# A change to a kernel

A Trainium2 kernel in raw Bass. Each change is traced through the code before it is run; then its result is given, and at the end why.

## The inputs

From the reference program:

~~~python
D_MODEL = 1024
BATCH = 1
SEQ = 512
DEPTH = 2
MLA_HEADS = 8
MLA_Q_LORA = 256
MLA_KV_LORA = 128
MLA_NOPE = 64
MLA_ROPE = 32
MLA_V = 64
SWA_HEADS = 8
SWA_KV_HEADS = 2
SWA_HEAD_DIM = 64
SWA_WINDOW = 128
SB_HEADS = 8
SB_HEAD_DIM = 64
D_FF = 4 * D_MODEL
BLOCK = 128
ROPE_THETA = 10000.0
EPS = 1e-6
N_BRANCHES = 3
MIX_A = MLA_HEADS * MLA_V
MIX_B = SWA_HEADS * SWA_HEAD_DIM
MIX_C = SB_HEADS * SB_HEAD_DIM
SPLIT_SIZES = (
    MLA_Q_LORA, MLA_KV_LORA, MLA_ROPE,
    SWA_HEADS * SWA_HEAD_DIM, SWA_KV_HEADS * SWA_HEAD_DIM, SWA_KV_HEADS * SWA_HEAD_DIM,
    SB_HEADS * SB_HEAD_DIM, SB_HEADS * SB_HEAD_DIM, SB_HEADS * SB_HEAD_DIM,
    N_BRANCHES * D_MODEL,
)
IN_WIDTH = sum(SPLIT_SIZES)
SPLIT_POINTS = [int(v) for v in np.cumsum(SPLIT_SIZES)[:-1]]
kernel_name = "hybrid_mla_swa_sinks_stickbreak_gated"
_drawn_inputs = setup_inputs
def setup_inputs(seed: int = 0) -> dict:
    key = jax.random.key(seed)
    ks = jax.random.split(key, 24)
    f32 = jnp.float32
    def dense(k, fan_in, fan_out):
        return jax.random.normal(k, (DEPTH, fan_in, fan_out), f32) * fan_in ** -0.5
    def gain(k, n):
        return 1.0 + 0.05 * jax.random.normal(k, (DEPTH, n), f32)
    x = jax.random.normal(ks[0], (BATCH, SEQ, D_MODEL), f32)
    start = jax.random.randint(ks[1], (BATCH, 1), 0, 1024, dtype=jnp.int32)
    positions = start + jnp.arange(SEQ, dtype=jnp.int32)[None, :]
    return {
        "x": x,
        "positions": positions,
        "g_mix_pre": gain(ks[2], D_MODEL),
        "w_in": dense(ks[3], D_MODEL, IN_WIDTH),
        "b_gate": 0.02 * jax.random.normal(ks[4], (DEPTH, N_BRANCHES * D_MODEL), f32),
        "g_q_lat": gain(ks[5], MLA_Q_LORA),
        "g_kv_lat": gain(ks[6], MLA_KV_LORA),
        "w_uq": dense(ks[7], MLA_Q_LORA, MLA_HEADS * (MLA_NOPE + MLA_ROPE)),
        "w_ukv": dense(ks[8], MLA_KV_LORA, MLA_HEADS * (MLA_NOPE + MLA_V)),
        "swa_sinks": 0.5 * jax.random.normal(ks[9], (DEPTH, SWA_HEADS), f32),
        "w_o_mla": dense(ks[10], MIX_A, D_MODEL),
        "w_o_swa": dense(ks[11], MIX_B, D_MODEL),
        "w_o_sb": dense(ks[12], MIX_C, D_MODEL),
        "w_out": dense(ks[13], D_MODEL, D_MODEL),
        "g_mix_post": gain(ks[14], D_MODEL),
        "g_mlp_pre": gain(ks[15], D_MODEL),
        "w_up": dense(ks[16], D_MODEL, D_FF),
        "w_down": dense(ks[17], D_FF, D_MODEL),
        "g_mlp_post": gain(ks[18], D_MODEL),
    }
def setup_inputs(seed=0):
    import zlib
    import numpy as np
    out = dict(_drawn_inputs(seed))
    spreads = {}
    factors = {'b_gate': 7.508, 'g_q_lat': 5.988, 'g_kv_lat': 3.084, 'swa_sinks': 7.632}
    for name, (base, spread) in spreads.items():
        noise = np.random.default_rng([zlib.crc32(name.encode()), seed]).standard_normal(out[name].shape)
        drawn = base * np.exp(spread * noise) if base else spread * noise
        out[name] = __import__('jax').numpy.asarray(drawn.astype(out[name].dtype))
    for name, factor in factors.items():
        out[name] = (out[name] * factor).astype(out[name].dtype)
    return out
~~~

## The kernel

This version passes the check below. Parts that the changes do not touch are left out, as marked.

~~~python
from contextlib import ExitStack
import concourse.bass as bass
import numpy as np
from concourse import mybir
ALU = mybir.AluOpType
ACT = mybir.ActivationFunctionType
F32 = mybir.dt.float32
F32R = mybir.dt.float32r
I32 = mybir.dt.int32
P = 128
DEPTH, D, SEQ = 2, 1024, 512
HEADS, HEAD = 8, 64
ROPE_DIM, Q_LORA, KV_LORA = 32, 256, 128
D_FF = 4096
# ... lines 15 to 18 left out
KT = D // P
NB = SEQ // P
PAIRS = HEADS // 2
CH = KT * P
GROUPS = D_FF // D
RING = 4
HALF = 5
ALL, HALF_A, HALF_B = slice(0, SEQ), slice(0, SEQ // 2), slice(SEQ // 2, SEQ)
HALVES = (HALF_A, HALF_B)
def order():
# ... lines 29 to 47 left out
    for p in range(PAIRS):
        more = p + 1 < PAIRS
        seq += own("stick", p + 1, 0) if more else own("gate", 2, 0)
        seq += turned("stick", 0, 2) if p == 0 else []
        seq += own("stick", p + 1, 1) if more else own("gate", 2, 1)
        seq += (own("stick_vt", p + 1) if more else own("gate", 2, 2)) + own("gate", 1, 2 * p)
        seq += (turned("stick", p + 1, 2) if more else own("gate", 2, 3)) + own("gate", 1, 2 * p + 1)
# ... lines 55 to 57 left out
    def halved(*name):
        return [e for t in range(HALF) for e in own(*name, t)] \
            + [((*name, t, h), (*name, t)) for h in range(2) for t in range(HALF, KT)]
    seq += halved("out")
    seq += [e for t in range(KT) for e in own("up", 0, t)]
    for g in range(GROUPS):
        if g + 1 < GROUPS:
            seq += [e for t in range(KT) for e in own("up", g + 1, t)]
        seq += [e for t in range(KT) for e in own("down", g, t)] if g + 1 < GROUPS else halved("down", g)
    return seq
ORDER = order()
T = {tile: k for k, (tile, _) in enumerate(ORDER)}
TILES = len(T)
C = {}
for _, _chunk in ORDER:
    if _chunk and _chunk not in C:
# ... lines 74 to 79 stand in the diff
FIRST = [(0, 1), (1, 2), (2, 4), (4, 8)]
APART = [("mla_k", 0)] + [("mla_v", j) for j in range(NB - 1)]
G = {tile: k for k, tile in enumerate(tile for tile in T if tile not in SIDE + APART)}
V_PRE, V_GATE, V_Q, V_KV, V_POST, V_MPRE, V_MPOST, V_SINK = 0, 8, 32, 34, 35, 43, 51, 59
VECS = V_SINK + HEADS
# ... lines 85 to 101 left out
POST, MPRE, MPOST = range(3)
# ... lines 103 to 110 left out
        self.sem, self.per, self.now = sem, per, now
    def __call__(self, n):
        return self.sem, self.per * self.now[0] + n
def trunk(nc, A_x, A_pos, A_w, A_vec, A_const, A_trig, A_first, out):
    x_spill = nc.dram_tensor("x_spill", (P, KT, SEQ), F32).ap()
    now = [0]
    with ExitStack() as ctx:
        at = [nc.sbuf_base + (-nc.sbuf_base) % 32]
        def place(name, shape, dt, offset=None):
            size = int(np.prod(shape[1:])) * 4
            if offset is None:
                offset = at[0]
                at[0] += size + (-size) % 32
            return nc.alloc_sbuf_tensor_at(name, shape, dt, offset=offset)
        def sem(name):
            return ctx.enter_context(nc.semaphore(name))
        h_hi, h_lo = (place(n, [P, KT, SEQ], F32R) for n in ("h_hi", "h_lo"))
        ring = at[0]
        raw = place("raw", [P, RING, CH], F32)
        w_lo = place("w_lo", [P, RING, CH], F32R, ring)
        w_hi = place("w_hi", [P, RING, CH], F32R)
# ... lines 132 to 134 left out
        vec_all = place("vec_all", [P, DEPTH * VECS], F32)
# ... lines 136 to 138 left out
        b_less = place("b_less", [P, DEPTH * KT], F32)
        def vec(i, rows=slice(0, P), layer=None):
            col = (now[0] if layer is None else layer) * VECS + i
            return vec_all[rows, col:col + 1]
        def less_b(i):
            col = now[0] * KT + i
            return b_less[:, col:col + 1]
        r1 = at[0]
# ... lines 147 to 152 stand in the diff
        y = place("y", [P, KT, SEQ], F32, r1 + 32768)
        r2 = at[0]
        at[0] += 36864
        x_home = at[0]
        x = place("x", [P, KT, SEQ], F32)
# ... lines 158 to 220 left out
        ra = place("ra", [P, SEQ], F32, r1 + 16384 + 6144)
        rb = place("rb", [P, SEQ], F32, r1 + 16384 + 8192)
        rp_hi = place("rp_hi", [P, SEQ], F32R, r1 + 16384 + 10240)
        rp_lo = place("rp_lo", [P, SEQ], F32R, r1 + 16384 + 12288)
        tables = [place(f"tt{i}", [P, SEQ], F32, r1 + 16384 + (10240, 12288, 2048)[i]) for i in range(3)]
        cos_r, sin_r = cf[:, 1, :], cf[:, 2, :]
        COS, SIN, QPE = (tab[:, i, :] for i in range(3))
        mqf = place("mqf", [P, SEQ], F32, r1 + 16384 + 14336)
# ... lines 229 to 239 left out
        ones_set, warmed = sem("ones_set"), sem("array_warmed")
        const_set = sem("const_set")
        angle_set = sem("angle_set")
        stored = sem("stored")
# ... lines 244 to 249 stand in the diff
        whi = signal("w_hi_ready", CHUNKS)
        wlo = signal("w_lo_ready", CHUNKS)
        full = signal("tile_full", TILES)
        side_free = signal("side_free", 2)
# ... lines 254 to 267 left out
        hlo = signal("h_lo_ready", 32)
        scaled_y = signal("scaled_y", 32)
        res = signal("residual", 32)
# ... lines 271 to 343 left out
        def cols_of(t, h):
            return HALVES[h] if t >= HALF else ALL
        def square_of(j, t, h):
            return (t, ALL) if j == MPRE else (t + h * (KT - HALF), cols_of(t, h))
# ... lines 348 to 351 left out
        def slot(name):
            if name in SIDE:
                return 2, 2 * now[0] + SIDE.index(name)
# ... lines 355 to 363 left out
            return (bank[5], bank[7], pv_bank, tile_bank(("mla_v", NB - 1)))[j]
        def freed(name):
            b, n = slot(name)
            return (free + [side_free.sem])[b], n + 1
# ... lines 368 to 374 stand in the diff
        def vt_at(p):
            return vt[1][:, :] if p else cf[:, 0, :]
        def gated_at(b, t):
            return gate2[:, t, :] if b == 2 and t < 4 else gate[:, t % 2, :]
# ... lines 379 to 382 left out
        with nc.Block() as block:
            @block.sync
            def _(sp):
                sp.dma_start(vec_all[:, :], A_vec).then_inc(vec_loaded, 16)
                for t in range(KT):
                    sp.dma_start(x[:, t, :], A_x[:, t, :]).then_inc(x_loaded[t], 16)
                for gc in range(3, DEPTH * CHUNKS):
# ... lines 390 to 398 stand in the diff
                        if t == 0:
                            sp.wait_ge(*full(T["o", 1, KT - 1] + 1))
# ... lines 401 to 408 stand in the diff
                    sp.dma_start(out[:, t, HALF_A], x[:, t, HALF_A]).then_inc(stored, 16)
                for t in range(KT):
                    sp.wait_ge(*res(3 * KT + t + 1))
                    sp.dma_start(out[:, t, HALF_B], x[:, t, HALF_B]).then_inc(stored, 16)
                sp.wait_ge(stored, 2 * 16 * KT)
            @block.tensor
            def _(pe):
                def three(o, pairs, start=True, last=True, mm=None):
                    n = len(pairs)
                    for i, ((a, al), (b, bl)) in enumerate(pairs):
                        for j, (s, m) in enumerate(((a, b), (a, bl), (al, b))):
# ... lines 420 to 424 left out
                def column_sums(to, parts):
                    for i, part in enumerate(parts):
# ... lines 427 to 432 left out
                def norm_sum(j, h=0):
                    e, cols = square_of(j, KT - 1, h)
                    pe.wait_ge(*summed(SUMMED_AT[j] + gathered(e - 1)))
                    pe.matmul(sum_bank(h)[:, cols], cst[:, ONE, :].bitcast(F32), acc[:, cols], start=True, stop=False)
                    pe.wait_ge(*squared(SQUARED_AT[j] + e + 1))
                    pe.matmul(sum_bank(h)[:, cols], cst[:, ONE, :].bitcast(F32), sq[:, e % 2, cols], start=False, stop=True)\
                      .then_inc(sum_all.sem, 1)
                def keep_warm(n):
                    for _ in range(n):
                        pe.matmul(bank[2][:, :], cst[:, ONE, :], cst[:, 0:4, :], start=True, stop=True,
                                  skip_group_check=True)
                def take_bank(name):
# ... lines 445 to 454 stand in the diff
                    take_bank(name)
                    for t in range(KT):
                        if ready:
                            pe.wait_ge(*ready[0](ready[1] + t + 1))
# ... lines 459 to 462 left out
                    mm.then_inc(full.sem, 1)
                def halved(name, hi, lo, j, ready=None):
                    for t, h, one in tiles_of(*name):
                        tile(one, hi, lo, ready if t == 0 else None,
                             (lambda: norm_sum(j)) if (t, h) == (HALF, 1) else None, cols_of(t, h))
                def three_halves(names, ready, j):
                    def piece(name, t, h):
                        cols = HALVES[h]
# ... lines 471 to 500 stand in the diff
                        if t in (0, 1, 2, 4):
                            pe.wait_ge(first_lo, (0, 1, 2, 4).index(t) + 1)
                        for name in names:
                            mm = three(tile_bank(name)[:, :], [(weight(C[name], t), (h_hi[:, t, :], h_lo[:, t, :]))],
                                       start=t == 0, last=t == KT - 1)
                            if t == KT - 1:
                                mm.then_inc(full.sem, 1)
                def turn(name, of_name, src):
                    pe.wait_ge(*freed(of_name))
                    take_bank(name)
                    for j in range(NB):
                        tok = slice(j * P, (j + 1) * P)
                        mm = pe.matmul(tile_bank(name)[:, tok], src[:, tok], cst[:, IDENT, :].bitcast(F32), start=j == 0,
                                       stop=True, skip_group_check=True)
                    mm.then_inc(full.sem, 1)
                def out_tile(b, t):
                    c, name = C["o", b, t // 2], ("o", b, t)
                    pe.wait_ge(*wlo(c + 1))
                    take_bank(name)
                    three(tile_bank(name)[:, :], [(weight(c, 4 * (t % 2) + q), (o_hi[b % 2][:, q, :], o_lo[b % 2][:, q, :]))
                                                  for q in range(PAIRS)]).then_inc(full.sem, 1)
# ... lines 522 to 557 left out
                def mla_q(h):
                    c = C["mla", h]
                    pe.wait_ge(*wlo(c + 1))
                    pe.wait_ge(*lat_l(2))
                    take_bank(("mla_q", h))
                    three(tile_bank(("mla_q", h))[:, :], [(weight(c, t), (cqn_hi[:, t, :], cqn_lo[:, t, :]))
                                                          for t in range(2)]).then_inc(full.sem, 1)
                    if h % 2 == 0:
# ... lines 566 to 569 left out
                        three(k_bank(h)[:, :], [(weight(c, 2), (ckn_hi[:, :], ckn_lo[:, :]))])\
                            .then_inc(full.sem, 1)
                def mla_v(j):
                    c, name = C["mla_v",], ("mla_v", j)
                    s, tok = chunk_at(c), slice(j * P, (j + 1) * P)
                    pe.wait_ge(*wlo(c + 1))
                    if j == NB - 1:
                        take_bank(name)
                    three(v_bank(j)[:, :], [((ckn_hi[:, tok], ckn_lo[:, tok]),
                                             (w_hi[:, s, 0:SEQ], w_lo[:, s, 0:SEQ]))]).then_inc(full.sem, 1)
# ... lines 580 to 603 left out
                def band_scores(t):
                    pe.wait_ge(*rpo_l(t + 2))
                    pe.wait_ge(*p_exp(banks_of(HEADS + 2 * t)))
                    for n, (j, q0, w, b, col) in enumerate(BANDED):
                        for i in range(3):
                            for r in range(2):
                                rows = slice(HEAD * r, HEAD * (r + 1))
# ... lines 611 to 623 left out
                def stick_scores(p):
# ... lines 625 to 629 left out
                    def piece(n, rows_of):
                        j, q0, w, b, col = CAUSAL[n]
                        key, query = slice(j * P, (j + 1) * P), slice(q0, q0 + w)
                        for i in range(3):
                            for r in rows_of:
                                rows = slice(HEAD * r, HEAD * (r + 1))
                                to, off = stick[r][b]
                                a = (stick_in_lo if i == 2 else stick_in_hi)(p, 1)[rows, key]
                                m = (stick_in_lo if i == 1 else stick_in_hi)(p, 0)[rows, query]
                                mm = pe.matmul(to[:, off + col:off + col + w], a, m, start=off + col == 0 and i == 0,
                                               stop=i == 2, skip_group_check=True)
                        return mm
                    piece(0, (0, 1)).then_inc(score_full.sem, 2)
                    piece(1, (0, 1))
                    piece(2, (0, 1)).then_inc(score_full.sem, 2)
                    piece(3, (0,)).then_inc(shared_half.sem, 1)
                    pe.wait_ge(*shared_half(p + 1))
                    piece(3, (1,)).then_inc(score_full.sem, 1)
# ... lines 648 to 674 left out
                def up(g):
# ... lines 676 to 680 left out
                        tile(("up", g, t), h_hi, h_lo)
                def down(g):
# ... lines 683 to 686 left out
                        tile(("down", g, t), u_hi[g % 2], u_lo[g % 2], (u_l, KT * g) if t == 0 else None)
# ... lines 688 to 691 left out
                for now[0] in range(DEPTH):
# ... lines 693 to 695 left out
                        three_tiles([("latent", i) for i in range(3)])
                    tile(("latent", 3), h_hi, h_lo, None, x_square_sum)
# ... lines 698 to 753 left out
                    for p in range(PAIRS):
                        more = p + 1 < PAIRS
# ... lines 756 to 784 left out
                        if more:
# ... lines 786 to 795 left out
                    up(0)
                    for g in range(GROUPS):
                        if g + 1 < GROUPS:
                            up(g + 1)
                        down(g)
                    if now[0] + 1 == DEPTH:
                        norm_sum(MPOST, 1)
            @block.scalar
            def _(act):
                LN_EXP = "natural_log_exp_and_others"
                def split(c):
# ... lines 807 to 815 stand in the diff
                       .then_inc(setup_act, 1)
                def square(j, t, src, h=0):
                    e, cols = square_of(j, t, h)
                    if e == 0 and (j or now[0]):
                        act.wait_ge(*summed(SUMMED_AT[j]))
                        act.wait_ge(*sum_all(SUMS_PRIOR[j]))
                    elif e == KT + 1:
                        act.wait_ge(*sum_all(SUM_OF[j, 0] + 1))
                    elif e > 1:
# ... lines 825 to 837 left out
                def tile_ready(name):
                    act.wait_ge(*full(T[name] + 1))
                def next_in(t, gain, cols=ALL):
                    act.activation(h_hi[:, t, cols], x[:, t, cols], ACT.Copy, scale=gain)\
                       .then_inc(hhi.sem, 2 if cols is ALL else 1)
                def x_square(t):
                    act.activation(xsq[:, t, :], x[:, t, :], ACT.Square).then_inc(x_sq.sem, 1)
                def soft_out(n):
                    to, rows = dn[0:HEAD, :], slice(HEAD, P)
                    if n < HEADS:
                        if n % 2:
                            to, rows = dn[HEAD:P, :], slice(0, HEAD)
# ... lines 850 to 861 left out
                def sink_exp(n):
# ... lines 863 to 865 left out
                    act.activation(dn[HEAD:P, :], bmxr[n % 2][HEAD:P, :].bitcast(F32), ACT.Exp, scale=-1.0,
                                   bias=vec(V_SINK + head, slice(HEAD, P))).then_inc(sink_e.sem, 1)
                def out_hi(n):
                    b, q = n // 2 // PAIRS, n // 2 % PAIRS
                    act.wait_ge(*pv_free(n + 1))
                    act.activation(o_hi[b][:, q, :], of[:, :], ACT.Copy).then_inc(o_h.sem, 1)
# ... lines 872 to 882 left out
                def soft_hi(n, src, dst):
# ... lines 884 to 886 left out
                    act.activation(dst, src, ACT.Copy).then_inc(p_h.sem, 1)
                def mla_q(h):
                    act.wait_ge(*mq_f(h + 1))
                    act.activation(mq_hi[:, h % 2, :], mqf[:, :], ACT.Copy).then_inc(mq_h.sem, 1)
                    if h % 2 == 0:
                        tile_ready(("mla_k", h))
                        for s in range(2):
                            act.activation(mk_hi[0:HEAD, s, :], k_bank(h)[HEAD * s:HEAD * (s + 1), :],
                                           ACT.Copy).then_inc(mk_h.sem, 1)
# ... lines 896 to 901 left out
                def rope(n, name, scale):
# ... lines 903 to 905 left out
                    act.activation(rp_hi[:, :], tile_bank(name)[:, :], ACT.Copy, scale=scale).then_inc(rp_h.sem, 1)
                def rope_out(n, dst):
                    act.wait_ge(*rp_sum(n + 1))
                    act.activation(dst, ra[:, :], ACT.Copy).then_inc(rpo_h.sem, 1)
                def stick_in(p, i):
# ... lines 911 to 922 left out
                    act.activation(stick_in_hi(p, i), src, ACT.Copy).then_inc(sbh.sem, 1)
# ... lines 924 to 931 left out
                def stick_hi(h):
# ... lines 933 to 935 left out
                    act.activation(sp_hi[:, :], fb[h % 2][:, :], ACT.Copy).then_inc(sp_h.sem, 1)
# ... lines 937 to 943 left out
                def stick_probs_hi(h):
                    act.wait_ge(*a_exp(3 * h + 3))
                    act.wait_ge(*pv_full(2 * HEADS + h))
                    act.activation(p_hi[:, :], fb[h % 2][:, :], ACT.Copy).then_inc(p_h.sem, 1)
                def stick_part(h):
# ... lines 949 to 951 left out
                    act.activation(ra[HEAD * (h % 2):HEAD * (h % 2 + 1), :], pv_bank[0:HEAD, :], ACT.Copy)                       .then_inc(sbo_part.sem, 1)
                def stick_out(p):
                    act.wait_ge(*sbo(2 * p + 2))
                    act.activation(o_hi[0][:, p, :], ra[:, :], ACT.Copy).then_inc(sbo_h.sem, 1)
# ... lines 956 to 966 left out
                def mix_high(t):
                    act.wait_ge(*mix_add(KT + t + 1))
                    act.activation(mix_hi[:, t, :], mix[:, t, :], ACT.Copy).then_inc(mix_h.sem, 1)
                def up(g):
# ... lines 971 to 986 left out
                def down(g):
                    for t in range(KT):
                        split(C["down", g, t] + 2)
                def out_part(t, h):
                    name = ("out", t, h) if t >= HALF else ("out", t)
                    cols = cols_of(t, h)
                    tile_ready(name)
                    act.activation(y[:, t, cols], tile_bank(name)[:, cols], ACT.Copy).then_inc(free_of(name), 1)
                    act.wait_ge(*freed(name))
                    square(POST, t, y, h)
                def down_part(t, h):
                    act.wait_ge(*freed(("down", GROUPS - 1, t, h) if t >= HALF else ("down", GROUPS - 1, t)))
                    square(MPOST, t, y, h)
                def first_high(i):
                    act.wait_ge(first_loaded[i], 16)
                    act.activation(first(w_hi, i), first(raw, i), ACT.Copy).then_inc(first_hi, 1)
# ... lines 1003 to 1021 left out
                act.sem_inc(whi.sem, 3)
# ... lines 1023 to 1029 left out
                act.activation(tri01[:, :], cst_f[:, TRI01 * P:(TRI01 + 1) * P], ACT.Copy).then_inc(const_set, 1)
# ... lines 1031 to 1033 left out
                for now[0] in range(DEPTH):
                    for i in range(3):
                        tile_ready(("latent", i))
                        act.activation(cf[:, i, :], tile_bank(("latent", i))[:, :], ACT.Copy)\
                           .then_inc(free_of(("latent", i)), 1)
                    for i in range(3):
                        act.wait_ge(*freed(("latent", i)))
# ... lines 1041 to 1051 left out
                    for i, to in enumerate((cqn_hi[:, 0, :], cqn_hi[:, 1, :], ckn_hi[:, :])):
                        act.wait_ge(*hf_set(i + 1))
                        act.activation(to, hf[:, i, :], ACT.Copy).then_inc(lat_h.sem, 1)
                    act.wait_ge(*kr_sum(1))
                    for s in range(2):
                        act.activation(mk_hi[HEAD:P, s, :], ra[HEAD:P, :], ACT.Copy).then_inc(kr_hi.sem, 1)
                    mla_q(0)
                    act.wait_ge(*kr_lo(1))
                    act.activation(mk_lo[HEAD:P, 1, :], mk_lo[HEAD:P, 0, :], ACT.Copy).then_inc(kr_lo.sem, 1)
# ... lines 1061 to 1070 left out
                    act.wait_ge(bias_less, DEPTH)
# ... lines 1072 to 1100 left out
                    act.activation(wv_hi[:, :, :, 0:HEAD],
                                   tile_bank(("swa_v",))[:, :].rearrange("p (j v d) -> p j v d", j=NB, v=2),
                                   ACT.Copy).then_inc(wv_h.sem, 1)
# ... lines 1104 to 1132 left out
                    for p in range(PAIRS):
                        h, more = 2 * p, p + 1 < PAIRS
# ... lines 1135 to 1173 left out
                        if not more:
# ... lines 1175 to 1187 left out
                        if t % 2:
                            split(C["o", 2, t // 2] + 2)
                            mix_high(t - 3)
                            mix_high(t - 2)
                    mix_high(KT - 2)
                    mix_high(KT - 1)
                    act.preload_act_table_set(LN_EXP)
# ... lines 1195 to 1212 stand in the diff
                        next_in(t, vec(V_MPRE + t), HALF_B)
                        if t == 3:
                            split(C["up", 0, 3])
                    up(0)
                    for g in range(GROUPS - 1):
                        up(g + 1)
                        down(g)
# ... lines 1220 to 1225 stand in the diff
                    if now[0] + 1 == DEPTH:
                        down_part(HALF + 1, 1)
                        down_part(HALF + 2, 1)
                        norm_guess(MPOST, 1)
                    else:
                        for t in range(KT):
                            act.wait_ge(*res(2 * KT + t + 1))
# ... lines 1233 to 1242 stand in the diff
                            next_in(t, vec(V_PRE + t, layer=now[0] + 1), HALF_B)
                            x_square(t)
                            act.dma_start(x_spill[:, t, :], x[:, t, :]).then_inc(spilled, 16)
                            if t == 3:
                                split(CHUNKS + 3)
            @block.vector
            def _(dve):
# ... lines 1250 to 1276 left out
                    dve.sem_inc(angle_set, 1)
                def split(c):
                    gc = now[0] * CHUNKS + c
                    if gc >= DEPTH * CHUNKS:
# ... lines 1281 to 1288 stand in the diff
                        return
                    dve.wait_ge(*squared(SQUARED_AT[j] + e + 1))
                    if t == 1:
                        if j or now[0]:
# ... lines 1293 to 1311 left out
                def next_lo(t, n, gain, cols=ALL):
                    dve.wait_ge(*hhi(n))
                    dve.scalar_tensor_tensor(out=h_lo[:, t, cols], in0=x[:, t, cols], scalar=gain,
                                             in1=h_hi[:, t, cols].bitcast(F32), op0=ALU.mult,
                                             op1=ALU.subtract).then_inc(hlo.sem, 2 if cols is ALL else 1)
                def residual(t, h, n0, gain, then):
                    cols, n1 = HALVES[h], n0 + KT * h
                    if t < KT:
                        n = n1 + t
                        if t > 2:
                            dve.wait_ge(*res(n - 2))
                        dve.scalar_tensor_tensor(out=hf[:, t % 3, cols], in0=y[:, t, cols], scalar=vec(gain + t),
                                                 in1=rstd[:, cols], op0=ALU.mult, op1=ALU.mult).then_inc(scaled_y.sem, 1)
                    if 1 <= t <= KT:
# ... lines 1326 to 1329 left out
                        dve.tensor_tensor(x[:, t - 1, cols], x[:, t - 1, cols], hf[:, (t - 1) % 3, cols], ALU.add)\
                           .then_inc(res.sem, 1)
                    if t > 1 and then:
                        then(t - 2, h)
                def tile_ready(name):
                    dve.wait_ge(*full(T[name] + 1))
# ... lines 1336 to 1343 left out
                def probs_lo(n, src, hi, lo):
                    dve.wait_ge(*p_h(n + 1))
                    dve.tensor_tensor(lo, src, hi.bitcast(F32), ALU.subtract).then_inc(p_l.sem, 1)
# ... lines 1347 to 1367 left out
                def soft_out(n):
                    dve.wait_ge(*den_inv(2 * n + 2))
                    rows = slice(HEAD * (n % 2), HEAD * (n % 2 + 1))
# ... lines 1371 to 1389 left out
                def mla_qk(h):
# ... lines 1391 to 1393 left out
                    if h % 2 == 0:
                        keys = k_bank(h)
                        dve.wait_ge(*mk_h(h + 1))
                        dve.tensor_tensor(mk_lo[0:HEAD, 0, :], keys[0:HEAD, :], mk_hi[0:HEAD, 0, :].bitcast(F32),
                                          ALU.subtract).then_inc(mk_l.sem, 1)
                        dve.wait_ge(*mk_h(h + 2))
                        dve.tensor_tensor(mk_lo[0:HEAD, 1, :], keys[HEAD:P, :], mk_hi[0:HEAD, 1, :].bitcast(F32),
                                          ALU.subtract).then_inc(k_freed(h)[0], 1)
# ... lines 1402 to 1428 left out
                def rope_turn(n, name, dst, hi):
# ... lines 1430 to 1437 left out
                    dve.tensor_tensor(dst, ra[:, :], hi.bitcast(F32), ALU.subtract).then_inc(rpo_l.sem, 1)
# ... lines 1439 to 1461 left out
                def stick_v_low(p):
                    name, v = ("stick", p, 2), sb_v[p % 2]
                    dve.wait_ge(*sbh(3 * p + 3))
                    dve.tensor_tensor(v[:, :, :, HEAD:P], tile_bank(name)[:, :].rearrange("p (j r d) -> p j r d", j=NB, r=2),
                                      v[:, :, :, 0:HEAD].bitcast(F32), ALU.subtract).then_inc(free_of(name), 1)
# ... lines 1467 to 1486 left out
                def stick_sum(h):
                    rows = slice(HEAD * (h % 2), HEAD * (h % 2 + 1))
                    dve.wait_ge(*sbo_part(h + 1))
                    dve.tensor_tensor(ra[rows, :], pv_bank[HEAD:P, :], ra[rows, :], ALU.add).then_inc(sbo.sem, 1)
# ... lines 1491 to 1513 left out
                def up(g):
                    for t in range(KT):
# ... lines 1516 to 1534 left out
                        dve.tensor_tensor(u_lo[g % 2][:, t, :], usq[:, n % 2, :], u_hi[g % 2][:, t, :].bitcast(F32),
                                          ALU.subtract).then_inc(u_l.sem, 1)
                        if g == 0:
                            gather(MPRE, t)
                def down(g):
                    for t in range(KT):
# ... lines 1541 to 1545 left out
                        else:
                            dve.wait_ge(*freed(("down", g - 1, t)))
# ... lines 1548 to 1587 left out
                dve.sem_inc(wlo.sem, 3)
# ... lines 1589 to 1596 left out
                for now[0] in range(DEPTH):
# ... lines 1598 to 1622 left out
                    def latent_lo(i, lo, hi):
                        dve.wait_ge(*lat_h(i + 1))
                        dve.tensor_tensor(lo, hf[:, i, :], hi.bitcast(F32), ALU.subtract).then_inc(lat_l.sem, 1)
                    tile_ready(("latent", 3))
                    kr_bank = tile_bank(("latent", 3))
                    dve.tensor_tensor(tmp[:, :], tab[:, 3, :], rstd_x[:, :], ALU.mult).then_inc(kr_part.sem, 1)
                    dve.wait_ge(*kr_part(1))
                    dve.tensor_tensor(rb[:, :], kr_bank[:, :], tmp[:, :], ALU.mult).then_inc(free_of(("latent", 3)), 1)
# ... lines 1631 to 1644 left out
                    dve.wait_ge(*freed(("latent", 3)))
# ... lines 1646 to 1648 left out
                    dve.tensor_tensor(mk_lo[HEAD:P, 0, :], ra[HEAD:P, :], mk_hi[HEAD:P, 0, :].bitcast(F32),
                                      ALU.subtract).then_inc(kr_lo.sem, 1)
# ... lines 1651 to 1707 left out
                    dve.tensor_tensor(wv_lo[:, :, :, 0:HEAD],
                                      tile_bank(("swa_v",))[:, :].rearrange("p (j v d) -> p j v d", j=NB, v=2),
                                      wv_hi[:, :, :, 0:HEAD].bitcast(F32), ALU.subtract).then_inc(free_of(("swa_v",)), 1)
# ... lines 1711 to 1744 left out
                    for p in range(PAIRS):
                        h, more = 2 * p, p + 1 < PAIRS
# ... lines 1747 to 1816 left out
                        gated(2, t + 1)
                        if t:
                            mix_low(t - 2)
                            mix_low(t - 1)
                    mix_low(KT - 2)
                    mix_low(KT - 1)
# ... lines 1823 to 1828 stand in the diff
                        next_lo(t, (2 + h) * KT + t + 1, vec(V_MPRE + t), HALVES[h])
                    for t in range(KT + 2):
# ... lines 1831 to 1842 stand in the diff
                        if t == 5:
                            split(C["up", 0, 3])
                    up(0)
                    for g in range(GROUPS - 1):
                        up(g + 1)
                        down(g)
                    more = now[0] + 1 < DEPTH
# ... lines 1850 to 1855 stand in the diff
                        next_lo(t, (4 + h) * KT + t + 1, vec(V_PRE + t, layer=now[0] + 1), HALVES[h])
                    for t in range(KT + 2):
                        residual(t, 0, 2 * KT, V_MPOST, layer_lo if more else None)
                        if t == 0:
# ... lines 1860 to 1872 stand in the diff
                        if t == 5 and more:
                            split(CHUNKS + 3)
            @block.gpsimd
            def _(pool):
# ... lines 1877 to 1891 left out
                for now[0] in range(DEPTH):
# ... lines 1893 to 1922 left out
def constants():
# ... lines 1924 to 1931 left out
    full, part = inv(HEAD)[row % (HEAD // 2)], inv(ROPE_DIM)[row % (ROPE_DIM // 2)]
# ... lines 1933 to 2010 left out
~~~

## The check

Each version is built for the chip and then run in the instruction-level simulator with its race detector on. The run must end, and the outputs must be finite and agree with the reference within bounds. A version can fail by a data race, a semaphore race, a deadlock, NaN or inf, wrong values, a read of memory that it has not written, or a refusal by the build. The simulator fills memory that was never written with NaN and refuses most reads of bytes that still belong to an earlier tile. The race detector takes semaphore waits and drains, with what follows from them, as order. Queue order serves between TensorE's matmuls and transposes, except in the row-tile case below; on another engine it does not order a compute instruction's write after an earlier compute instruction's read, whatever the distance. It also counts as data races, when nothing orders them, two engines on one PSUM bank and 32-partition quadrant, reads included; two matmuls from different row tiles of one tiling mode into one bank and quadrant; and two Pool instructions in which different Q7 cores both read or both write the same 16 partitions, the cores being counted from each operand's start partition. A wait on an engine's compute instruction covers its earlier compute instructions. Most reads of SBUF or PSUM bytes last written under another tensor's name are refused, padding included.

## Change 1, to the kernel above

~~~diff
--- before.py
+++ after.py
@@ -74,6 +74,10 @@
         C[_chunk] = len(C)
 CHUNKS = len(C)
 LAST = [max(T[tile] for tile, chunk in ORDER if chunk and C[chunk] == c) for c in range(CHUNKS)]
+SIDE_CHUNKS = [l * CHUNKS + C[name] for l in range(DEPTH) for name in (("latent", 1), ("latent", 2), ("up", 0, 1), ("up", 0, 2))
+               if l or name[0] == "up"]
+IN_RING = [gc for gc in range(DEPTH * CHUNKS) if gc not in SIDE_CHUNKS]
+RING_AT = {gc: n for n, gc in enumerate(IN_RING)}
 WIDTH = [4 * P if name == ("mla_v",) else (3 - name[1] % 2) * P if name[0] == "mla" else CH for name in C]
 OUT_CHUNKS = [C["out", t] for t in range(KT)]
 SIDE = [("latent", 2), ("up", 0, 2)]
@@ -147,6 +151,9 @@
         at[0] += 49152
         o_hi = [place("o_hi0", [P, PAIRS, SEQ], F32R, r1)]
         o_lo = [place("o_lo0", [P, PAIRS, SEQ], F32R, r1 + 8192)]
+        side_raw = place("side_raw", [P, 2, CH], F32, r1 + 8192)
+        side_lo = place("side_lo", [P, 2, CH], F32R, r1 + 8192)
+        side_hi = place("side_hi", [P, 2, CH], F32R, r1 + 24576)
         mix = place("mix", [P, KT, SEQ], F32, r1 + 32768)
         u_hi = [place("u_hi0", [P, KT, SEQ], F32R, r1)]
         u_lo = [place("u_lo0", [P, KT, SEQ], F32R, r1 + 16384)]
@@ -244,6 +251,7 @@
         spilled = sem("x_spilled")
         setup_act, setup_dve = sem("setup_act"), sem("setup_dve")
         loaded = [sem(f"loaded{s}") for s in range(RING)]
+        side_loaded = [sem(f"side_loaded{s}") for s in range(2)]
         free = [sem(f"tile_free{b}") for b in range(2)]
         def signal(name, per):
             return Signal(sem(name), per, now)
@@ -368,7 +376,17 @@
         def free_of(name):
             return freed(name)[0]
         def chunk_at(c):
-            return (now[0] * CHUNKS + c) % RING
+            return RING_AT[now[0] * CHUNKS + c] % RING
+        def chunk_in(gc, ring_buffer, side_buffer):
+            if gc in RING_AT:
+                return ring_buffer[:, RING_AT[gc] % RING, :]
+            return side_buffer[:, SIDE_CHUNKS.index(gc) % 2, :]
+        def landed(gc):
+            if gc in RING_AT:
+                n = RING_AT[gc]
+                return loaded[n % RING], 16 * (n // RING + (n % RING == 3))
+            n = SIDE_CHUNKS.index(gc)
+            return side_loaded[n % 2], 16 * (n // 2 + 1)
         def first(buffer, i):
             a, b = FIRST[i]
             return buffer[:, 0:3, :].rearrange("p s k -> p (s k)")[:, 3 * P * a:3 * P * b]
@@ -390,9 +408,13 @@
                     c = gc % CHUNKS
                     if gc == RING:
                         sp.dma_start(cst_f[:, :], A_const).then_inc(const_loaded, 16)
-                    if gc >= RING:
-                        now[0] = (gc - RING) // CHUNKS
-                        sp.wait_ge(*full(LAST[(gc - RING) % CHUNKS] + 1))
+                    if gc in SIDE_CHUNKS:
+                        now[0] = gc // CHUNKS - (c < C["up", 0, 1])
+                        sp.wait_ge(*full(T[("o", 2, KT - 1) if c >= C["up", 0, 1] else ("down", GROUPS - 2, KT - 1)] + 1))
+                    elif gc >= RING:
+                        gone = IN_RING[RING_AT[gc] - RING]
+                        now[0] = gone // CHUNKS
+                        sp.wait_ge(*full(LAST[gone % CHUNKS] + 1))
                     now[0] = gc // CHUNKS
                     if c in OUT_CHUNKS:
                         t = OUT_CHUNKS.index(c)
@@ -401,8 +423,8 @@
                             if now[0]:
                                 sp.wait_ge(spilled, 16 * KT * now[0])
                         sp.dma_start(x[:, t, :], (x_spill if now[0] else A_x)[:, t, :]).then_inc(x_loaded[t], 16)
-                    sp.dma_start(raw[:, gc % RING, 0:WIDTH[c]], A_w[gc // CHUNKS, c][:, 0:WIDTH[c]])\
-                      .then_inc(loaded[gc % RING], 16)
+                    sp.dma_start(chunk_in(gc, raw, side_raw)[:, 0:WIDTH[c]], A_w[gc // CHUNKS, c][:, 0:WIDTH[c]])\
+                      .then_inc(landed(gc)[0], 16)
                 now[0] = DEPTH - 1
                 for t in range(KT):
                     sp.wait_ge(*res(2 * KT + t + 1))
@@ -445,10 +467,11 @@
                     if slot(name)[1]:
                         pe.wait_ge(free_of(name), slot(name)[1])
                 def weight(c, i):
-                    s = chunk_at(c)
                     if not now[0] and c < 3:
                         s, i = divmod(3 * i + c, KT)
-                    return (w_hi[:, s, i * P:(i + 1) * P], w_lo[:, s, i * P:(i + 1) * P])
+                        return (w_hi[:, s, i * P:(i + 1) * P], w_lo[:, s, i * P:(i + 1) * P])
+                    gc, rows = now[0] * CHUNKS + c, slice(i * P, (i + 1) * P)
+                    return (chunk_in(gc, w_hi, side_hi)[:, rows], chunk_in(gc, w_lo, side_lo)[:, rows])
                 def tile(name, hi, lo, ready=None, halfway=None, cols=ALL):
                     c = chunk_of(name)
                     pe.wait_ge(*wlo(c + 1))
@@ -471,30 +494,21 @@
                         return three(tile_bank(name)[:, cols],
                                      [(weight(C[name], t), (h_hi[:, t, cols], h_lo[:, t, cols]))],
                                      start=t == 0 and h == 0, last=t == KT - 1)
-                    ahead = 3
-                    for name in names[0:2]:
+                    for name in names:
                         pe.wait_ge(*wlo(C[name] + 1))
                         take_bank(name)
-                    for t in range(ahead):
-                        pe.wait_ge(*hlo(ready + t + 1))
-                        for name in names[0:2]:
-                            piece(name, t, 0)
-                        if t == 1:
-                            layer = now[0]
-                            now[0] = layer - (j == MPOST)
-                            norm_sum(j, 1)
-                            now[0] = layer
-                    pe.wait_ge(*wlo(C[names[2]] + 1))
-                    take_bank(names[2])
-                    for t in range(ahead):
-                        piece(names[2], t, 0)
                     for h in range(2):
-                        for t in range(0 if h else ahead, KT):
+                        for t in range(KT):
                             pe.wait_ge(*hlo(ready + KT * h + t + 1))
                             for name in names:
                                 mm = piece(name, t, h)
                                 if h and t == KT - 1:
                                     mm.then_inc(full.sem, 1)
+                            if (t, h) == (0, 0):
+                                layer = now[0]
+                                now[0] = layer - (j == MPOST)
+                                norm_sum(j, 1)
+                                now[0] = layer
                 def three_tiles(names):
                     for t in range(KT):
                         pe.wait_ge(*hlo(2 * t + 2))
@@ -807,9 +821,10 @@
                     gc = now[0] * CHUNKS + c
                     if gc >= DEPTH * CHUNKS:
                         return
-                    act.wait_ge(loaded[gc % RING], 16 * (gc // RING + (gc % RING == 3)))
+                    act.wait_ge(*landed(gc))
                     w = WIDTH[c % CHUNKS]
-                    act.activation(w_hi[:, gc % RING, 0:w], raw[:, gc % RING, 0:w], ACT.Copy).then_inc(whi.sem, 1)
+                    act.activation(chunk_in(gc, w_hi, side_hi)[:, 0:w], chunk_in(gc, raw, side_raw)[:, 0:w], ACT.Copy)\
+                       .then_inc(whi.sem, 1)
                 def table_sin(n, to, i, rows):
                     act.wait_ge(angle_set, n)
                     act.activation(to[rows, :], tab[rows, i, :], ACT.Sin, scale=trig[rows, 4 * i + 3:4 * i + 4])\
@@ -1195,18 +1210,23 @@
                     for t in range(KT):
                         if t < KT - 1:
                             split(C["out", t] + 2)
+                        if t >= KT - 2:
+                            split(C["up", 0, 1] + 2 - KT + t)
                         out_part(t, 0)
                     norm_guess(POST)
                     out_part(HALF, 1)
                     for t in range(KT):
+                        if t < 2:
+                            act.wait_ge(*res(t + 1))
+                            next_in(t, vec(V_MPRE + t), HALF_A)
+                            if t == 0:
+                                out_part(HALF + 1, 1)
+                            continue
                         act.wait_ge(*res(t + 1))
                         next_in(t, vec(V_MPRE + t), HALF_A)
-                        if t == 0:
-                            out_part(HALF + 1, 1)
-                            split(C["up", 0, 1])
-                        elif t == 2:
+                        if t == 2:
                             out_part(HALF + 2, 1)
-                            split(C["up", 0, 2])
+                        elif t == 4:
                             norm_guess(POST, 1)
                     for t in range(KT):
                         act.wait_ge(*res(KT + t + 1))
@@ -1220,6 +1240,8 @@
                     for t in range(KT):
                         if t < KT - 1:
                             split(C["down", GROUPS - 1, t] + 2)
+                        if t >= KT - 2:
+                            split(CHUNKS + 3 - KT + t)
                         down_part(t, 0)
                     norm_guess(MPOST)
                     down_part(HALF, 1)
@@ -1233,10 +1255,9 @@
                             next_in(t, vec(V_PRE + t, layer=now[0] + 1), HALF_A)
                             if t == 0:
                                 down_part(HALF + 1, 1)
-                                split(CHUNKS + 1)
                             elif t == 2:
                                 down_part(HALF + 2, 1)
-                                split(CHUNKS + 2)
+                            elif t == 4:
                                 norm_guess(MPOST, 1)
                         for t in range(KT):
                             act.wait_ge(*res(3 * KT + t + 1))
@@ -1281,8 +1302,8 @@
                         return
                     dve.wait_ge(*whi(c + 1))
                     w = WIDTH[c % CHUNKS]
-                    dve.tensor_tensor(w_lo[:, gc % RING, 0:w], raw[:, gc % RING, 0:w],
-                                      w_hi[:, gc % RING, 0:w].bitcast(F32), ALU.subtract).then_inc(wlo.sem, 1)
+                    dve.tensor_tensor(chunk_in(gc, w_lo, side_lo)[:, 0:w], chunk_in(gc, raw, side_raw)[:, 0:w],
+                                      chunk_in(gc, w_hi, side_hi)[:, 0:w].bitcast(F32), ALU.subtract).then_inc(wlo.sem, 1)
                 def gather(j, t, h=0):
                     e, cols = square_of(j, t, h)
                     if t in (0, KT - 1):
@@ -1823,6 +1844,8 @@
                     for t in range(KT):
                         if t < KT - 1:
                             split(C["out", t] + 2)
+                        if t >= KT - 2:
+                            split(C["up", 0, 1] + 2 - KT + t)
                         gather(POST, t)
                     norm_refine(POST)
                     def mlp_lo(t, h):
@@ -1831,12 +1854,9 @@
                         residual(t, 0, 0, V_POST, mlp_lo)
                         if t == 0:
                             gather(POST, HALF, 1)
-                        elif t == 2:
+                        elif t == 3:
                             gather(POST, HALF + 1, 1)
-                            split(C["up", 0, 1])
-                        elif t == 4:
-                            split(C["up", 0, 2])
-                        elif t == 5:
+                        elif t == 6:
                             norm_refine(POST, 1)
                     for t in range(KT + 2):
                         residual(t, 1, 0, V_POST, mlp_lo)
@@ -1850,6 +1870,8 @@
                     for t in range(KT):
                         if t < KT - 1:
                             split(C["down", GROUPS - 1, t] + 2)
+                        if t >= KT - 2:
+                            split(CHUNKS + 3 - KT + t)
                         down_part(t, 0)
                     norm_refine(MPOST)
                     def layer_lo(t, h):
@@ -1860,13 +1882,9 @@
                             down_part(HALF, 1)
                         elif t == 2:
                             down_part(HALF + 1, 1)
-                            if more:
-                                split(CHUNKS + 1)
                         elif t == 3:
                             down_part(HALF + 2, 1)
-                        elif t == 4 and more:
-                            split(CHUNKS + 2)
-                        elif t == 5:
+                        elif t == 6:
                             norm_refine(MPOST, 1)
                     for t in range(KT + 2):
                         residual(t, 1, 2 * KT, V_MPOST, layer_lo if more else None)
~~~

### Trace

1. The hunks, in order.
- Module level: `SIDE_CHUNKS`, `IN_RING` and `RING_AT` split the weight chunks between the ring and a side pair.
- Placement: `side_raw`/`side_lo` at r1+8192..16384 and `side_hi` at r1+24576..32768.
- New semaphores `side_loaded[0..1]`.
- Helpers: `chunk_at`, `chunk_in`, `landed`.
- SP: the waits before a load, its destination and its semaphore.
- PE: `weight` picks the buffer. `three_halves` takes three banks at the start and calls `norm_sum(j, 1)` after the first k-step.
- ACT: `split` uses the helpers. Splits of up 0,1 and 0,2 and of the next latent 1 and 2 move into the out/down loops, and `norm_guess(.., 1)` moves to t == 4.
- DVE: the same moves, with POST `gather(HALF+1, 1)` at t == 3 and `norm_refine(.., 1)` at t == 6.

2. Indexing. Call u1, u2 the gc of up 0,1 and 0,2. The list is [u1, u2, CHUNKS+1, CHUNKS+2, CHUNKS+u1, CHUNKS+u2], so `% 2` gives slots 0,1,0,1,0,1 and `16 * (n // 2 + 1)` gives 16, 32, 48 on each semaphore. For the ring, n=3 waits `loaded[3]` at 16; n=4 waits `loaded[0]` at 16, since chunks 0 to 2 arrive through `first_loaded`; n=7 waits `loaded[3]` at 32. One DMA is in flight per side semaphore, because slot reuse is gated by tiles that follow consumption. Counts agree.

3. Split order. `whi` and `wlo` count chunks, so both engines must split in C order. In the out loop t=0..5 splits out 2..7 and t=6 splits up 0,0. Then t=6 adds C[up 0,1]+2-8+6 = up 0,1, and t=7 adds up 0,2. Up 0,3 follows where it did. In the down loop t=6 splits CHUNKS+0, then CHUNKS+3-8+6 = CHUNKS+1; t=7 gives CHUNKS+2. DVE has the same sequence. In the last layer `gc >= DEPTH * CHUNKS` returns. Order holds.

4. Do the earlier splits starve on SP? The load of up 0,0 waits for the last tile of the ring chunk four earlier, out 4, which is a whole tile. ACT at t=6 has drained out 0..4 and half A of out 5, and out 4 needs only the split made at t=2. SP then issues u1 and u2 behind `full(T["o", 2, 7] + 1)`, long met. Up 0,3 waits for out 5, i.e. tile (out,5,1), behind both side loads. For the next layer CHUNKS+0 waits for (down,3,4), then CHUNKS+1 and +2 wait for (down,2,7) of the previous layer, `now[0] = 1 - 1`. No cycle here.

5. Ring reuse in layer 1. CHUNKS+3 follows down 5, +4 follows down 6, +5 follows down 7, +6 follows latent 0. `gone // CHUNKS` sets the layer for `full`, and both slot and predecessor come from `RING_AT`, so the slot written is the slot drained.

6. Bytes under the side pair. `side_raw` covers half of `u_hi0` (t=4..7) and all of `o_lo0`; `side_hi` covers `u_lo0` t=4..7 plus rb, rp_hi, rp_lo, two `tables` and mqf. Could the DMA land on `o_lo0` still being read? SP waits for ("o",2,7), the last PE reader. Could DVE's `gated(2, 7)` still read something there? SP's preceding wait on out 4 lies after PE has consumed the mix operands, so all gating is behind it. The r1 attention temporaries precede that as well. This closes for readers finished by the mix.

7. Could `up(0)` overwrite side weights while up 0,1 and 0,2 are still multiplied? The last k-step issues up 0,0, 0,1, 0,2 in turn, so `full` of up 0,0 arrives first. A `u_hi0[:, 0]` write lands at r1+0..2048 and `u_lo0[:, 0]` at r1+16384, outside both side areas. Index 4 begins at r1+8192 and r1+24576, and it needs tile up 0,4, behind every side matmul in PE order. The Trainium skill's TensorE page says matmuls start and complete in program order, so that `full` covers them.

8. For latents 1 and 2 of layer 1, (down,2,7) is the last reader of u[0], since group 3 uses u[1]. rb is written after `tile_ready(("latent", 3))`, behind the side reads. The addresses of xsq, cf, hf and tab are in lines left out; nothing printed puts them in the two areas. `hf` is live in the residual; if it sits at r1+16384, just below ra, it ends at r1+22528, still clear.

9. Names. DVE writes `side_lo` from `side_raw` and `side_hi` at identical element positions, as the ring does; w = CH for all side chunks. PE reads `side_hi`/`side_lo` only after `wlo`, under the names ACT and DVE wrote. Later u writes come before u reads. F32R operands in SBUF are what the ring uses, and the offsets are multiples of 32.

10. `three_halves` and its banks. All three `take_bank` calls now come first. Up 0,0 and 0,1 take the two rotating banks, released for out by ACT's `out_part(6,1)` at t=0 and `out_part(7,1)` at t=2. The third is the side bank, with `side_free` count 2*now+1, satisfied after latent 2. Could the third bank be the one of `norm_sum(j, 1)`? The earlier code wrote the third bank right after that sum with only `wlo` and `side_free` between, and neither covers the later `norm_guess` read. A shared bank would already have conflicted there, so the banks are distinct. Accumulation start is still (t,h) = (0,0) per bank; half B lands on columns whose bits were cleared.

11. Deadlock around POST. ACT t=0: res 1, next_in 0, out_part(6,1). t=1: next_in 1. t=2: res 3, next_in 2, out_part(7,1). t=4: next_in 4, then `norm_guess` waits for the sum. DVE t=2 runs mlp_lo(0). t=3 gives res 3 and gathers e=9, squared at ACT t=0. t=4 runs mlp_lo(2), whose next_in precedes out_part(7,1). PE has the banks after ACT t=2 and hlo 1 after DVE t=2, then needs gathered e=9 (DVE t=3) and squared e=10 (ACT t=2). ACT's square e=10 reuses the slot of e=8, gathered at DVE t=0. DVE t=6 runs mlp_lo(4), satisfied by next_in(4) before `norm_guess`, then `norm_refine`. No cycle.

12. MPOST. ACT `down_part(6,1)` waits for the bank release at DVE t=2, where DVE needs only next_in 0. DVE t=3 needs next_in 1, after that ACT part. ACT `down_part(7,1)` needs DVE t=3, whose residual gives the res for next_in 2. DVE t=5 needs next_in 3, and DVE t=6 needs next_in 4, before `norm_guess`. PE banks are freed at DVE t=2 and 3. In the last layer PE runs `norm_sum(MPOST, 1)` at the end without bank waits from the next layer. This terminates.

13. Does the later `norm_refine` deliver half B too late? `residual(t, 1, ..)` begins only after the whole half-A loop, and t=6 lies inside that loop. The half-A multiplications use `rstd[:, HALF_A]`. The scratch of `norm_refine` is in lines left out.

14. Weighing. Counts, split order, bank rotation and the wait chains close. The riskiest new access is the write of `side_raw`/`side_hi` over r1 while residual or latent work runs. It is closed for the known tenants by the wait on ("o",2,7) or ("down",2,7) and by u indices 0..3 staying outside. The residual risk is an unprinted placement such as xsq or cf. The forecast is a pass.

Verdict before the run: it passes the check (chance of passing: 79 in 100).

### Result

The version passed the check.

## Why change 1 passed

A near version read memory that it had not written, or went out of bounds:

~~~text
RuntimeError: Attempt to read data for sbuf tensor side_raw_64 (id: 21) accessed memory that's potentially conflicting with
  - side_lo_65 (line 128, 
~~~

From that version to this one:

~~~diff
--- before.py
+++ after.py
@@ -1209,9 +1209,8 @@
                     act.preload_act_table_set(LN_EXP)
                     for t in range(KT):
-                        split(C["out", t] + 2)
-                        if t == KT - 2:
-                            split(C["up", 0, 1])
-                        elif t == KT - 1:
-                            split(C["up", 0, 2])
+                        if t < KT - 1:
+                            split(C["out", t] + 2)
+                        if t >= KT - 2:
+                            split(C["up", 0, 1] + 2 - KT + t)
                         out_part(t, 0)
                     norm_guess(POST)
@@ -1240,9 +1239,8 @@
                         down(g)
                     for t in range(KT):
-                        split(C["down", GROUPS - 1, t] + 2)
-                        if t == KT - 2:
-                            split(CHUNKS + 1)
-                        elif t == KT - 1:
-                            split(CHUNKS + 2)
+                        if t < KT - 1:
+                            split(C["down", GROUPS - 1, t] + 2)
+                        if t >= KT - 2:
+                            split(CHUNKS + 3 - KT + t)
                         down_part(t, 0)
                     norm_guess(MPOST)
@@ -1845,9 +1843,8 @@
                     mix_low(KT - 1)
                     for t in range(KT):
-                        split(C["out", t] + 2)
-                        if t == KT - 2:
-                            split(C["up", 0, 1])
-                        elif t == KT - 1:
-                            split(C["up", 0, 2])
+                        if t < KT - 1:
+                            split(C["out", t] + 2)
+                        if t >= KT - 2:
+                            split(C["up", 0, 1] + 2 - KT + t)
                         gather(POST, t)
                     norm_refine(POST)
@@ -1872,9 +1869,8 @@
                     more = now[0] + 1 < DEPTH
                     for t in range(KT):
-                        split(C["down", GROUPS - 1, t] + 2)
-                        if t == KT - 2:
-                            split(CHUNKS + 1)
-                        elif t == KT - 1:
-                            split(CHUNKS + 2)
+                        if t < KT - 1:
+                            split(C["down", GROUPS - 1, t] + 2)
+                        if t >= KT - 2:
+                            split(CHUNKS + 3 - KT + t)
                         down_part(t, 0)
                     norm_refine(MPOST)
~~~

The easiest place to break is the handover between the two split sequences. `side_raw` and `side_lo` share the bytes at `r1 + 8192`, so a chunk can be split only once per load: DVE's subtraction replaces the raw words that ACT's copy reads.

`C["out", t] + 2` already names up 0,0 at t = 6 and up 0,1 at t = 7. The near version called it on every trip and also called `split(C["up", 0, 1])` at t = 6. Up 0,1 was therefore split at t = 6 and again at t = 7. The second pass meets an already satisfied `landed` wait and reads `side_raw` where `side_lo` lies. That is the message's conflict of `side_raw_64` with `side_lo_65`. The message names no chunk; up 0,1 is likely, as it comes before the same doubling of `CHUNKS + 1` in the down loop.

Here `if t < KT - 1:` stops the first sequence at up 0,0. `split(C["up", 0, 1] + 2 - KT + t)` then gives up 0,1 and up 0,2. The down loops end with `CHUNKS`, `CHUNKS + 1` and `CHUNKS + 2`, once each, alike on ACT and DVE. `whi` and `wlo`, which count chunks, stay in step.

The refusal rule comes from the check's text and the message; the overlap comes from the code.

On a chip. No chip run of this version is shown, and a pass in the simulator leaves that open.

The trace in hindsight. The forecast was right. Step 3 decided it: one split per chunk in C order, though it did not say that a repeat would read bytes already holding `side_lo`.
Step 6 is false in "after PE has consumed the mix operands": the wait on out 4 leaves out 5, 6 and 7 still to read them.
Step 10 is false in "only `wlo` and `side_free` between": the old code also had k-step 2 of two tiles behind its `hlo` wait. That wait does not cover the later `norm_guess` either, so its conclusion stands, but it leaned on the old code passing.
Steps 8, 10 and 13 rested partly on lines left out (hf, xsq, cf, the sum bank, `norm_refine` scratch). The pass settles in the simulator that none of them conflicts.

To carry over. When chunks leave a shared split loop for their own calls and raw and low parts share bytes, list the chunk index of every split call at the seam and check that each appears exactly once, in the same order on both engines.
